# A change to a kernel

A Trainium2 kernel in raw Bass for eight cores. Each change is traced through the code before it is run; then its result is given, and at the end why.

## The inputs

From the reference program:

~~~python
D_MODEL = 1024
BATCH = 4
SEQ = 8192
DEPTH = 1
CHUNK = 64
MIX_WIDTH = D_MODEL
CONV_WIDTH = MIX_WIDTH // 2
CONV_GROUPS = 8
CONV_K = 3
GMLP_WIDTH = MIX_WIDTH - CONV_WIDTH
GMLP_HEADS = 8
GMLP_HEAD_DIM = GMLP_WIDTH // GMLP_HEADS
GMLP_BLOCK = 128
D_FF = 4 * D_MODEL
IN_PROJ = 3 * CONV_WIDTH + 2 * GMLP_WIDTH
EPS = 1e-6
kernel_name = "hybrid_conv_gmlp_parallel_block"
def setup_inputs(seed: int = 0) -> dict:
    key = jax.random.key(seed)
    ks = jax.random.split(key, 16)
    f32 = jnp.float32
    nrm = lambda k, shape, scale: (jax.random.normal(k, shape, f32) * scale)
    return {
        "x": jax.random.normal(ks[0], (BATCH, SEQ, D_MODEL), f32),
        "norm1_g": 1.0 + nrm(ks[1], (DEPTH, D_MODEL), 0.02),
        "w_in": nrm(ks[2], (DEPTH, D_MODEL, IN_PROJ), D_MODEL ** -0.5),
        "conv_w": nrm(ks[3], (DEPTH, CONV_WIDTH, CONV_K), CONV_K ** -0.5),
        "gmlp_ln_g": 1.0 + nrm(ks[4], (DEPTH, GMLP_WIDTH), 0.02),
        "gmlp_ln_b": nrm(ks[5], (DEPTH, GMLP_WIDTH), 0.02),
        "gmlp_ws": nrm(ks[6], (DEPTH, GMLP_HEADS, GMLP_BLOCK, GMLP_BLOCK), GMLP_BLOCK ** -0.5),
        "gmlp_bs": 1.0 + nrm(ks[7], (DEPTH, GMLP_HEADS, GMLP_BLOCK), 0.02),
        "out_norm_conv_g": 1.0 + nrm(ks[8], (DEPTH, CONV_WIDTH), 0.02),
        "out_norm_gmlp_g": 1.0 + nrm(ks[9], (DEPTH, GMLP_WIDTH), 0.02),
        "w_out": nrm(ks[10], (DEPTH, MIX_WIDTH, D_MODEL), MIX_WIDTH ** -0.5),
        "norm2_g": 1.0 + nrm(ks[11], (DEPTH, D_MODEL), 0.02),
        "w_up": nrm(ks[12], (DEPTH, D_MODEL, D_FF), D_MODEL ** -0.5),
        "w_down": nrm(ks[13], (DEPTH, D_FF, D_MODEL), D_FF ** -0.5),
        "final_g": 1.0 + nrm(ks[14], (D_MODEL,), 0.02),
    }
~~~

## The kernel

This version passes the check below. Parts that the changes do not touch are left out, as marked.

~~~python
import contextlib
import random
import numpy as np
import concourse.bass as bass
import concourse.mybir as mybir
from concourse.bass_utils import run_bass_kernel_spmd
F32 = mybir.dt.float32
BF16 = mybir.dt.bfloat16
F16 = mybir.dt.float16
ALU = mybir.AluOpType
AF = mybir.ActivationFunctionType
NCORES = 8
D = 1024
SEQ = 8192
BATCH = 4
TOK = SEQ * BATCH // NCORES
MT = 512
NMT = TOK // MT
NGRP = NMT // 2
EPS = 1e-6
NPRM = 52
HW = 32
KB = 1024
ENGS = ("pe", "act", "dve", "pool", "sp")
DMA_FIRST, DMA_LAT = 2.3, {"sp": 2.0, "act": 2.0, "pool": 3.5}
class Op:
    __slots__ = ("eng", "fn", "dma_key", "deps", "needs_inc", "sem", "semval", "waits", "idx", "occ", "dur",
                 "nbytes", "preds", "succs", "npred", "ready_t", "start", "finish", "key", "banks", "opens", "late",
                 "margin", "packet",
                 "fixed")
class Bank:
    def __init__(self, log):
        self.ops, self.left, self.phys = [], 0, None
        log.append(self)
    def __getitem__(self, ix):
        return Late(self, lambda t: t[ix])
    def keys(self):
        return [("ps", id(self))]
class Late:
    def __init__(self, bank, fn):
        self.bank, self.fn = bank, fn
    def rearrange(self, *a, **k):
        return Late(self.bank, lambda t: self.fn(t).rearrange(*a, **k))
    def ap(self):
        return self.fn(self.bank.phys)
def real(x):
    return x.ap() if isinstance(x, Late) else x
class Queues:
    def __init__(self, rate=310e3):
        self.rate, self.t, self.work = rate, DMA_FIRST, {"sp": [], "pool": [], "act": []}
    def drain(self, work, until):
# ... lines 52 to 65 left out
        return end
    def issue(self, eng, t, nbytes, weight):
        if t > self.t:
            self.drain(self.work, t)
            self.t = t
        self.work[eng].append([float(nbytes), weight])
        return self.drain({q: [list(x) for x in w] for q, w in self.work.items()}, 1e9)[eng] + DMA_LAT[eng]
class Sched:
    def __init__(self):
        self.ops = []
        self.last_w = {}
        self.readers = {}
        self.groups = {}
    def add(self, eng, fn, reads=(), writes=(), occ=0.1, dur=None, dma_key=None, nbytes=0, key=None, banks=(), margin=0.0,
            packet=1.0, group=None):
        op = Op()
        op.margin, op.packet = margin, packet
        op.eng, op.fn, op.dma_key, op.idx, op.nbytes = eng, fn, dma_key, len(self.ops), nbytes
        op.occ = occ
        op.dur = occ + 0.09 if dur is None else dur
        op.key, op.fixed = op.idx if key is None else key, key is not None
        op.banks = banks
        op.opens = None
        for b in banks:
            if not b.ops:
                op.opens = b
            b.ops.append(op)
            b.left += 1
        op.deps, op.needs_inc, op.sem, op.semval, op.waits = [], False, None, None, []
        deps = {}
        for k in reads:
            for w in self.last_w.get(k, ()):
                deps[id(w)] = w
        for k in writes:
            joins = group is not None and self.groups.get(k, (None, None))[0] == group
            for w in self.groups[k][1] if joins else list(self.last_w.get(k, ())) + self.readers.get(k, []):
                deps[id(w)] = w
        for k in reads:
            self.readers.setdefault(k, []).append(op)
        for k in writes:
            if group is not None and self.groups.get(k, (None, None))[0] == group:
                self.last_w[k].append(op)
                continue
            self.groups[k] = (group, list(self.last_w.get(k, ())) + self.readers.get(k, []))
            self.last_w[k] = [op]
            self.readers[k] = []
        deps.pop(id(op), None)
        op.deps = list(deps.values())
        self.ops.append(op)
        return op
# ... lines 116 to 186 left out
        def dur(o):
            return o.dur if o.dma_key is None else o.occ + o.nbytes / dma_rate + DMA_LAT[o.eng] + 2 * o.margin
# ... lines 189 to 212 left out
    def place(self, ops, phys, lat=0.12):
# ... lines 214 to 231 left out
        while True:
            best = None
            for e in ENGS:
# ... lines 235 to 238 left out
                def ready_at(o):
                    if o.opens is None:
                        return o.ready_t
                    if len(free) <= reserve and o.idx > unopened[min(3, len(unopened) - 1)]:
                        return 1e9
                    return max(o.ready_t, soon)
# ... lines 245 to 247 left out
                op = min((o for o in lst if ready_at(o) <= horizon), key=lambda o: (o.key, o.idx))
                if best is None or (horizon, op.idx) < best[0]:
                    best = ((horizon, op.idx), op)
            if best is None:
# ... lines 252 to 260 left out
            op.start = st
            occ = op.occ
            if op.eng == "pe":
                if st - t_free["pe"] > 3.0:
                    cold = 3.4
                if cold > 0:
                    occ *= 2
                    cold -= occ
            t_free[op.eng] = st + occ
            if op.dma_key is not None:
                op.finish = queues.issue(op.eng, st + op.occ, op.nbytes, op.packet) + op.margin
            else:
                op.finish = st + op.dur - op.occ + occ
            order.append(op)
            for b in op.banks:
# ... lines 276 to 285 left out
    def resolve(self):
        keys = []
        for op in self.ops:
            op.waits = [d for d in op.deps if not (d.eng == "pe" and op.eng == "pe")]
            for d in op.waits:
                d.needs_inc = True
# ... lines 292 to 326 left out
    def __init__(self, nc, base):
        self.nc, self.base = nc, base
    def buf(self, name, off, shape, dt):
        esz = 4 if dt == F32 else 2
        n = int(np.prod(shape))
        t = self.nc.alloc_sbuf_tensor_at(name, [128] + list(shape), dt, offset=self.base + off)
        return Buf(t, off, n * esz // shape[0])
class Buf:
    def __init__(self, t, off, stride):
        self.t, self.off, self.stride = t, off, stride
    def __getitem__(self, ix):
        return self.t[ix]
    def keys(self, i=0, n=1):
        a = self.off + i * self.stride
        b = self.off + (i + n) * self.stride
        return [("sb", p) for p in range(a // KB, (b + KB - 1) // KB)]
def build_program():
    nc = bass.Bass("TRN2", target_bir_lowering=False)
    S = Sched()
    def din(name, shape):
        return nc.dram_tensor(name, shape, F32, kind="ExternalInput").ap()
# ... lines 348 to 357 left out
    wo_d = din("wo", [2, 128, 4 * 1024])
    wup_d = din("wup", [16, 128, 2048])
    wdn_d = din("wdn", [2, 4, 128, 4096])
    oN = nc.dram_tensor("oN", [NMT, 4, 128, 1024], F32, kind="ExternalOutput").ap()
    x1_d = nc.dram_tensor("x1_s", [NMT, 4, 128, 1024], F32, kind="Internal").ap()
    h2_d = nc.dram_tensor("h2_s", [NMT, MT, 1024], F16, kind="Internal").ap()
    wsu_d = nc.dram_tensor("wsu_s", [16, 128, 3584], F16, kind="Internal").ap()
    wsd_d = nc.dram_tensor("wsd_s", [2, 4, 128, 8, 512], F16, kind="Internal").ap()
    es = contextlib.ExitStack()
    with es:
        base = (nc.sbuf_base + 1023) // 1024 * 1024
        ar = Arena(nc, base)
        PS = [es.enter_context(nc.psum_tensor(f"PS{i}", [128, MT], F32)) for i in range(8)]
        PRM = ar.buf("PRM", 0, [NPRM], F32)
        ONESD = ar.buf("ONESD", 256, [128], BF16)
        ONESE = ar.buf("ONESE", 512, [128], BF16)
        ONE1 = ar.buf("ONE1", 768, [64], F16)
        SMALL = ar.buf("SMALL", 1 * KB, [64], F32)
        BIAS = ar.buf("BIAS", 2 * KB, [4, 128], F32)
        WST = ar.buf("WST", 4 * KB, [8, 128], F16)
        EPST = SMALL[:, 0:1]
        LNS, LNR, WMEAN = SMALL[:, 4:8], SMALL[:, 8:12], SMALL[:, 16:24]
        SSX, SS1, SSF = SMALL[:, 36:40], SMALL[:, 40:44], SMALL[:, 48:56]
        o = 6
        WV = ar.buf("WV", o * KB, [8, 512], F16)
        WCXB = [ar.buf(f"WCXB{c}", (o + 8 + 6 * c) * KB, [8, 3, 128], F16) for c in range(4)]
        WU = ar.buf("WU", (o + 32) * KB, [8, 512], F16)
        DUMP = [ar.buf(f"DUMP{i}", (o + 40 + i) * KB, [MT], BF16) for i in range(2)]
        DUMPW = ar.buf("DUMPW", (o + 40) * KB, [2, MT], BF16)
        Z = ar.buf("Z", (o + 42) * KB, [4, 640], F32)
        YA = ar.buf("YA", (o + 52) * KB, [4, MT], F32)
        YB = ar.buf("YB", (o + 60) * KB, [4, MT], F32)
        SQ = [ar.buf(f"SQ{i}", (o + a) * KB, [4, MT], BF16) for i, a in enumerate((78, 68))]
        YN = ar.buf("YN", (o + 68) * KB, [7, 4, MT // 2], F16)
        HT = [ar.buf("HT0", (o + 126) * KB, [8, MT], F16), ar.buf("HT1", (o + 82) * KB, [8, MT], F16)]
        XQ = [ar.buf(f"XQ{i}", (o + a) * KB, [8, MT], BF16) for i, a in enumerate((126, 90))]
        PREP = [ar.buf(f"PREP{i}", (o + a) * KB, [7, 4, 128], F16) for i, a in enumerate((90, 97))]
        RS1 = [ar.buf(f"RS1{i}", (o + a) * KB, [MT], F32) for i, a in enumerate((78, 68))]
        HTK = [ar.buf(f"HTK{i}", (o + a) * KB, [2, MT], F16) for i, a in enumerate((104, 106, 108, 198))]
        RSX = ar.buf("RSX", (o + 104) * KB, [MT], F32)
        X = [ar.buf(f"X{i}", (o + a) * KB, [8, MT], F32) for i, a in enumerate((134, 110, 150))]
        STG = [ar.buf(f"STG{i}", (o + a) * KB, [4, MT], F32) for i, a in enumerate((134, 142, 182, 166, 174))]
        STC = [ar.buf(f"STC{i}", (o + a) * KB, [4, 3, 128], F32) for i, a in enumerate((134, 142, 182, 166, 174))]
        WO = ar.buf("WO", (o + 166) * KB, [7, 4, MT], F16)
        VH = ar.buf("VH", (o + 194) * KB, [4, MT], F16)
        RU = [ar.buf(f"RU{i}", (o + 8 * i) * KB, [7, 4, 128], F16) for i in range(6)]
        RD = [ar.buf(f"RD{i}", (o + 8 * i) * KB, [8, 512], F16) for i in range(6)]
        A2 = ar.buf("A2", (o + 48) * KB, [8, 7, MT], BF16)
        SN = [ar.buf(f"SN{i}", (o + a) * KB, [3, MT], F32) for i, a in enumerate((104, 142, 182))]
        SN4 = ar.buf("SN4", (o + 110) * KB, [MT], F32)
        DUMPF = ar.buf("DUMPF", (o + 112) * KB, [2, MT], BF16)
        H2 = ar.buf("H2", (o + 114) * KB, [7, 4, MT], F16)
        R = [ar.buf("RA", (o + 150) * KB, [8, MT], F32), ar.buf("RB", (o + 166) * KB, [8, MT], F32)]
        GFR = ar.buf("GFR", (o + 188) * KB, [2, MT], F32)
        assert base + (o + 200) * KB <= nc.sbuf_top
        XH = YB[:, 0, 0:8 * HW].rearrange("p (k j) -> p k j", k=8)
        RSH = YB[:, 1, 0:HW]
        CH = YB[:, 2, 0:4 * HW].rearrange("p (c j) -> p c j", c=4)
        ZH = YB[:, 3, 0:4 * HW].rearrange("p (c j) -> p c j", c=4)
        HQ = [ar.buf("HQ0", (o + 68) * KB, [8, HW], BF16), ar.buf("HQ1", (o + 69) * KB, [8, HW], F16)]
        SQH, HH = HQ[0][:, :, :], HQ[1][:, :, :]
        WSB = [ar.buf(f"WSB{i}", (o + 150 + 2 * i) * KB, [MT], F32) for i in range(3)]
        BSF = WSB[2][:, :].rearrange("p (c i) -> p c i", c=4)
        WSF = [WSB[i][:, :].rearrange("p (h i) -> p h i", h=4) for i in range(2)]
        G1, G2, GF, GCONV, GGM, GLN, BLN, CW = 0, 8, 16, 24, 28, 32, 36, 40
        CONST, ONES = [("const",)], [("const0",)]
        def pcol(b, k):
            return PRM[:, b + k:b + k + 1]
        rot = {}
        def nxt(name, n):
            v = rot.get(name, 0)
            rot[name] = (v + 1) % n
            return v
        banks = []
        def bank8():
            return Bank(banks)
        def pe(bank, mms, reads):
            def fn(e):
                ins = None
                for (o_, l, r, st, sp) in mms:
                    ins = e.matmul(real(o_), lhsT=l, rhs=r, start=st, stop=sp, skip_group_check=True)
                return ins
            occ = sum(max(r.shape[-1], 64) for (_o, _l, r, _s, _p) in mms) / 2370.0
            S.add("pe", fn, reads=reads, writes=bank.keys(), occ=occ, dur=occ + 0.2, banks=[bank])
        def act(out, in_, func, reads, writes, n=MT, **kw):
            aps = sum(1 for v in kw.values() if not isinstance(v, (int, float)))
            S.add("act", lambda e: e.activation(out=out, in_=real(in_), func=func, **kw), reads=reads, writes=writes,
                  occ=(n / 1.2 + 100 + 70 * aps) / 1000, dur=(n / 1.2 + 290 + 70 * aps) / 1000,
                  banks=[in_.bank] if isinstance(in_, Late) else [])
        def dve(fn, reads, writes, n=MT, rate=1, src=None):
            S.add("dve", fn, reads=reads, writes=writes, occ=(n / rate + 90) / 960,
                  dur=(n / rate + 237) / 960, banks=[src.bank] if isinstance(src, Late) else [])
        def tt(out, in0, in1, op, reads, writes, n=MT, rate=1):
            dve(lambda e: e.tensor_tensor(out=out, in0=real(in0), in1=in1, op=op), reads, writes, n, rate, in0)
        def stt(out, in0, scalar, in1, op0, op1, reads, writes, n=MT):
            dve(lambda e: e.scalar_tensor_tensor(out=out, in0=real(in0), scalar=scalar, in1=in1, op0=op0, op1=op1),
                reads, writes, n + 53, 1, in0)
        def scale(ap, col, keys, n):
            dve(lambda e: e.tensor_scalar(out=ap, in0=ap, scalar1=col, scalar2=None, op0=ALU.mult), keys + CONST,
                keys, n, 4)
        def dma(eng, out, in_, reads, writes, dkey, nbytes, key=None, margin=0.5, packet=1.0):
            S.add(eng, lambda e: e.dma_start(out=out, in_=in_), reads=reads, writes=writes, dma_key=dkey,
                  nbytes=nbytes, occ={"sp": 0.6, "act": 0.5, "pool": 1.0}[eng], key=key, margin=margin, packet=packet)
        def rstd(out_ap, bank, n, writes, in_ap=None, reads=None):
            act(out_ap, bank[:, 0:n] if in_ap is None else in_ap, AF.Ln,
                (bank.keys() if reads is None else reads) + ONES, writes, n=n, bias=EPST, scale=1.0)
            act(out_ap, out_ap, AF.Exp, writes, writes, n=n, scale=-0.5)
        def halve(q, n):
            h = n // 2
            tt(q[:, 0:h, :], q[:, 0:h, :], q[:, h:n, :], ALU.add, q.keys(0, n), q.keys(0, h), n=h * MT, rate=2)
        def warm(reads, n):
            bank = bank8()
            pe(bank, [(bank[:, 0:128], ONESD[:, :], ONESD[:, :], True, True)] * n, ONES + reads)
        def stats(src, q, n, ones, rows=2, first=False):
            bank = bank8()
            for j in range(0, n, 2):
                act(q[:, j:j + 2, :], src[:, j:j + 2, :], AF.Square, src.keys(j, 2), q.keys(j, 2), n=2 * MT)
            while n > rows:
                halve(q, n)
                n //= 2
            for i in range(0, n, 2):
                pe(bank, [(bank[:, :], ones[:, :], q[:, j, :], j == 0, j == n - 1) for j in (i, i + 1)],
                   q.keys(i, 2) + ONES)
                if first:
                    warm(q.keys(i, 2), 8 if i + 2 < n else 52)
            return bank
        def first(n=[-1000]):
            n[0] += 1
            return n[0]
        def load_x(m, chain=None):
            b = X[(m + 1) % 3]
            for j in range(4):
                after = [] if chain is None else chain[-3]
                landed = [("landed", "x", m, j)]
                dma("sp" if m < 3 else "pool", rows(b, j), xN[m, j], after, b.keys(2 * j, 2) + landed,
                    ("xl", m < 3, (m + 1) % 3, j),
                    4 * 128 * 2 * MT, key=first() if m < 3 else None, margin=0.5 if m < 2 else 4.0)
                if chain is not None:
                    chain.append(landed)
        def load_first(js):
            for j in js:
                src = xT[0, :, 2 * MT * j:2 * MT * (j + 1)].rearrange("p (k t) -> p k t", k=2)
                dma("sp", X[1][:, 2 * j:2 * j + 2, :], src, [], X[1].keys(2 * j, 2), ("xf", j), 4 * 128 * 2 * MT,
                    key=first())
        def rows(b, s):
            return b[:, 2 * s:2 * s + 2, :].rearrange("p a n -> p (a n)")
        def turn(out, in_, reads, writes, dkey, nbytes, group=None, margin=1.0):
            S.add("sp", lambda e: e.dma_start_transpose(out=out, in_=in_), reads=reads, writes=writes, dma_key=dkey,
                  nbytes=2.6 * nbytes, occ=0.6, margin=margin, packet=0.7, group=group)
        def squares(b, s, dump, acc, key):
            act(dump[:, :, :], b[:, 2 * s:2 * s + 2, :], AF.Square, b.keys(2 * s, 2), dump.keys(0, 2) + [key],
                n=2 * MT + 170, accum_out=acc)
        def rstd_rows(ap, n, reads, writes):
            act(ap, ap, AF.Ln, reads + ONES, writes, n=n, bias=EPST, scale=1.0 / D)
            act(ap, ap, AF.Exp, writes, writes, n=n, scale=-0.5)
        def normed_rows(b, s, col, reads, x=False):
            i = nxt("htx", 2) if x else 2 + nxt("hth", 2)
            if x:
                dve(lambda e: e.tensor_scalar(out=HTK[i][:, :, :], in0=b[:, 2 * s:2 * s + 2, :], scalar1=col,
                                              scalar2=None, op0=ALU.mult),
                    b.keys(2 * s, 2) + reads, HTK[i].keys(0, 2), n=2 * MT, rate=2)
            else:
                act(HTK[i][:, :, :], b[:, 2 * s:2 * s + 2, :], AF.Identity, b.keys(2 * s, 2) + reads,
                    HTK[i].keys(0, 2), n=2 * MT, scale=col)
            return i, HTK[i][:, :, :].rearrange("p a n -> p (a n)"), HTK[i].keys(0, 2)
        def x_stats(m):
            b = X[(m + 1) % 3]
            for s in range(4):
                squares(b, s, DUMPW, SSX[:, s:s + 1], ("ssx", s))
            keys = [("ssx", s) for s in range(4)]
            rstd_rows(SSX, 4, keys, keys)
        def load_h(m, chain):
            h = HT[m % 2]
            for k in range(0, 8, 4):
                landed = [("landed", "h", m, k)]
                dma("pool", h[:, k:k + 4, :], xT[m, :, MT * k:MT * (k + 4)].rearrange("p (k t) -> p k t", k=4),
                    chain[-3], h.keys(k, 4) + landed, ("hl", m % 2, k), 4 * 128 * 4 * MT,
                    key=first(), margin=1.0, packet=1.7)
                chain.append(landed)
        def x_norm(m):
            b, h = X[(m + 1) % 3], HT[m % 2]
            for s in range(4):
                i, ap, keys = normed_rows(b, s, SSX[:, s:s + 1], [("ssx", s)], True)
                turn(h[:, :, 128 * s:128 * s + 128], ap, keys, h.keys(0, 8), ("xt", i), 2 * 128 * 1024, group=("ht", m), margin=3.0)
        def normalize(out, src, rs, k0, n):
            tt(out[:, k0:k0 + n, :], src[:, k0:k0 + n, :],
               rs[:, :].unsqueeze(1).broadcast_to([128, n, MT]), ALU.mult, src.keys(k0, n) + rs.keys(),
               out.keys(k0, n), n=n * MT)
        def first_norm(m, bank):
            rs, src = (RS1[0], X[1]) if m == 0 else (RSX, HT[m % 2])
            rstd(rs[:, :], bank, MT, rs.keys())
            for k in range(0, 8, 2):
                normalize(HT[m % 2], src, rs, k, 2)
        def halo():
            act(SQH, XH, AF.Square, YB.keys(0), HQ[0].keys(), n=256)
            bank = bank8()
            pe(bank, [(bank[:, 0:HW], ONESD[:, :], SQH[:, k, :], k == 0, k == 7) for k in range(8)],
               HQ[0].keys() + ONES)
            rstd(RSH, bank, HW, YB.keys(1))
            tt(HH, XH, RSH.unsqueeze(1).broadcast_to([128, 8, HW]), ALU.mult, YB.keys(0, 2), HQ[1].keys(), n=8 * HW)
        def halo_c(c):
            w, bank = WCXB[c], bank8()
            pe(bank, [(bank[:, HW * j:HW * (j + 1)], w[:, k, j, :], HH[:, k, :], k == 0, k == 7)
                      for j in range(2) for k in range(8)], HQ[1].keys() + w.keys(0, 8))
            act(CH[:, c, :], bank[:, 0:HW], AF.Identity, bank.keys(), YB.keys(2), n=HW)
            tt(ZH[:, c, :], bank[:, HW:2 * HW], CH[:, c, :], ALU.mult, bank.keys() + YB.keys(2), YB.keys(3), n=HW)
            dve(lambda e: e.tensor_copy(out=Z[:, c, 126:128], in_=ZH[:, c, HW - 2:HW]), YB.keys(3), Z.keys(c), n=2)
        def stage_v(m):
            h = HT[m % 2]
# ... lines 567 to 581 left out
        def stage_conv(m, c):
            h, w = HT[m % 2], WCXB[c]
            bC, bX, bB = bank8(), bank8(), bank8()
            nk = 2 if m < 1 else 4
            for k0 in range(0, 8, nk):
                for j, bank in enumerate((bC, bX, bB)):
                    pe(bank, [(bank[:, :], w[:, k, j, :], h[:, k, :], k == 0, k == 7)
                              for k in range(k0, k0 + nk)], h.keys(k0, nk) + w.keys(k0, nk))
            act(Z[:, c, 128:640], bC[:, :], AF.Identity, bC.keys(), Z.keys(c))
            tt(Z[:, c, 128:640], bX[:, :], Z[:, c, 128:640], ALU.mult, bX.keys() + Z.keys(c), Z.keys(c))
            act(YA[:, c, :], Z[:, c, 128:640], AF.Identity, Z.keys(c) + CONST, YA.keys(c), scale=pcol(CW, 3 * c + 2))
            for i in (1, 0):
                stt(YA[:, c, :], Z[:, c, 126 + i:638 + i], pcol(CW, 3 * c + i), YA[:, c, :], ALU.mult, ALU.add,
                    Z.keys(c) + YA.keys(c) + CONST, YA.keys(c))
            tt(YA[:, c, :], bB[:, :], YA[:, c, :], ALU.mult, bB.keys() + YA.keys(c), YA.keys(c))
            act(Z[:, c, 126:128], Z[:, c, 638:640], AF.Identity, Z.keys(c), Z.keys(c), n=2)
        def stage_su(m, c):
            h = HT[m % 2]
            bS, bU = bank8(), bank8()
            pe(bS, [(bS[64 * hh:64 * hh + 64, t * 128:(t + 1) * 128],
                     VH[:, t, (2 * c + hh) * 64:(2 * c + hh + 1) * 64], WST[:, 2 * c + hh, :], True, True)
                    for t in range(4) for hh in range(2)], VH.keys(0, 4) + WST.keys(0, 8))
            pe(bU, [(bU[:, :], WU[:, k, c * 128:(c + 1) * 128], h[:, k, :], k == 0, k == 7) for k in range(8)],
               h.keys(0, 8) + WU.keys(0, 8))
            bias_b = BIAS[:, c, :].unsqueeze(1).broadcast_to([128, 4, 128])
            stt(YB[:, c, :].rearrange("p (t i) -> p t i", t=4), bS[:, :].rearrange("p (t i) -> p t i", t=4),
                pcol(GLN, c), bias_b, ALU.mult, ALU.add, bS.keys() + [("BIAS",)] + CONST, YB.keys(c))
            tt(YB[:, c, :], bU[:, :], YB[:, c, :], ALU.mult, bU.keys() + YB.keys(c), YB.keys(c))
        def y_norm(src, q, quads, rows):
            rs = RS1[SQ.index(q)]
            rstd(rs[:, :], stats(src, q, 4, ONESE, rows), MT, rs.keys())
            for i, quad in enumerate(quads):
                ts = slice(i * MT // 2, (i + 1) * MT // 2)
                tt(YN[:, quad, :, :], src[:, :, ts], rs[:, ts].unsqueeze(1).broadcast_to([128, 4, MT // 2]), ALU.mult,
                   src.keys(0, 4) + rs.keys(), YN.keys(quad), n=2 * MT)
        def out_proj(m):
            x = X[(m + 1) % 3]
            for u in range(2):
                def prod(bank, p, first, last):
                    a, b = p
                    pe(bank, [(bank[:, :], YN[:, b, k, 128 * u:128 * u + 128], WO[:, a, k, :], first and k == 0,
                               last and k == 3) for k in range(4)],
                       YN.keys(b) + WO.keys(a))
                def add(h, d_, bank):
                    j = 2 * (2 * h + u) + d_
                    tt(x[:, j, :], bank[:, :], x[:, j, :], ALU.add, bank.keys() + x.keys(j), x.keys(j))
                winograd(prod, add, 0, 1)
                for h in range(2):
                    s = 2 * h + u
                    squares(x, s, DUMPW if m + 1 < NMT else DUMPF, SS1[:, 2 * u + h:2 * u + h + 1], ("ss1", u, h))
                    dma("sp", x1_d[m, s], rows(x, s), x.keys(2 * s, 2), [("x1", m, s)], ("xs", (m + 1) % 3, s),
                        4 * 128 * 2 * MT, margin=3.0)
                keys = [("ss1", u, h) for h in range(2)]
                rstd_rows(SS1[:, 2 * u:2 * u + 2], 2, keys, keys)
                for h in range(2):
                    s = 2 * h + u
                    i, ap, hk = normed_rows(x, s, SS1[:, 2 * u + h:2 * u + h + 1], [("ss1", u, h)])
                    dma("act", h2_d[m, 128 * s:128 * s + 128, :], ap, hk, [("h2d", m, s)], ("hs", i), 2 * 128 * 1024)
        def wsum(p, n):
            tt(p[:, 4, :, :], p[:, 3, :, :], p[:, 2, :, :], ALU.add, p.keys(2, 2), p.keys(4), n=4 * n, rate=2)
            tt(p[:, 3:6:2, :, :], p[:, 0:1, :, :].broadcast_to([128, 2, 4, n]), p[:, 3:5, :, :], ALU.subtract,
               p.keys(0) + p.keys(3, 2), p.keys(3) + p.keys(5), n=8 * n, rate=2)
            tt(p[:, 6, :, :], p[:, 1, :, :], p[:, 5, :, :], ALU.add, p.keys(1) + p.keys(5), p.keys(6), n=4 * n, rate=2)
        def combine(p, dst, src, dkeys, reads, margin):
            i, lkey, skey = dkeys
            dma("pool", p[:, 0:4, :, :], src, reads,
                p.keys(0, 4), lkey, 4 * 128 * 2048, margin=margin, packet=1.7)
            wsum(p, 128)
            dma("sp", dst, p[:, :, :, :], p.keys(0, 7), [("ws", i)], skey, 2 * 128 * 3584, margin=5.0, packet=1.4)
        def prep(i, n):
            combine(PREP[n], wsu_d[i].rearrange("p (a k n) -> p a k n", a=7, k=4),
                    wup_d[i].rearrange("p (a k n) -> p a k n", a=4, k=4), (i, ("pl", n), ("ps", n)),
                    WO.keys(3) if i < 2 else [], 5.0)
        def half(i, pace):
            p, a, h = i // 8, (0, 1, 3, 2)[i // 2 % 4], i % 2
            dma("pool", wsd_d[p, a, 64 * h:64 * h + 64].rearrange("p q n -> p (q n)"), wdn_d[p, a, 64 * h:64 * h + 64],
                pace, [("wd", p, a, h)], ("wh", i % 4), 4 * 64 * 4096, margin=5.0, packet=1.7)
        P1, P2, P3, P4, P5, P6, P7 = (0, 3), (1, 4), (6, 1), (2, 6), (4, 2), (5, 5), (3, 0)
        RG = len(RU)
        LAST = (P1, P2, P5, P6, P3, P7, P4)
        ORDER = (P1, P2, P6, P7, P4, P5, P3)
        free = list(range(RG))
        cur = {}
        def load_w(n):
            s, kind = free.pop(0), plan[n]
            if kind[0] == "c":
                b, i = RU[s], kind[1]
                dma("pool", b[:, 0:4, :, :], wup_d[i].rearrange("p (a k n) -> p a k n", a=4, k=4), [], b.keys(0, 4),
                    ("wc", s), 4 * 128 * 2048, margin=4.0, packet=1.7)
                wsum(b, 128)
                dma("sp", wsu_d[i].rearrange("p (a k n) -> p a k n", a=7, k=4), b[:, :, :, :], b.keys(0, 7),
                    [("ws", i)], ("wt", s), 2 * 128 * 3584, margin=3.0, packet=1.4)
                return s
            if kind[0] == "u":
                b = RU[s]
                dma("sp", b[:, :, :, :], wsu_d[kind[1]].rearrange("p (a k n) -> p a k n", a=7, k=4), [("ws", kind[1])],
                    b.keys(0, 7), ("wl", s), 2 * 128 * 3584, margin=3.0, packet=1.4)
                return s
            b, (_, p, a) = RD[s], kind
            cur[a] = s
            def form(i, x, y, op):
                d, x, y = RD[cur[i]], RD[cur[x]], RD[cur[y]]
                for q in (0, 4):
                    tt(d[:, q:q + 4, :], x[:, q:q + 4, :], y[:, q:q + 4, :], op, x.keys(q, 4) + y.keys(q, 4),
                       d.keys(q, 4), n=4 * MT, rate=2)
            if kind[0] == "d":
                dma("sp", b[:, :, :], wsd_d[p, a], [("wd", p, a, h) for h in range(2)], b.keys(0, 8), ("wl", s),
                    2 * 128 * 4096, margin=3.0, packet=1.4)
            elif a == 4:
                form(4, 3, 2, ALU.add)
# ... lines 692 to 697 left out
        def tsum(v, kf, n, done=[]):
            tt(v(0, 3, 2), v(1, 3, 1), v(2, 4, 1), ALU.subtract, kf(1) + kf(2) + kf(3), kf(0) + kf(2), n=2 * n, rate=2)
            tt(v(5, 6, 1), v(2, 3, 1), v(1, 2, 1), ALU.subtract, kf(1) + kf(2), kf(5), n=n, rate=2)
            tt(v(6, 7, 1), v(4, 5, 1), v(5, 6, 1), ALU.add, kf(4) + kf(5), kf(6) + done, n=n, rate=2)
        def h2_part(g, h):
            m = 2 * g + h
            for kk in range(2):
                q = ((3, 2), (4, 1))[kk][h]
                turn(H2[:, q, :, :], h2_d[m, :, 512 * kk:512 * kk + 512], [("h2d", m, s) for s in range(4)], h2k(q),
                     ("h2t", q), 2 * 512 * 512, margin=4.0)
                for k in range(4):
                    scale(H2[:, q, k, :], pcol(G2, 4 * kk + k), h2k(q, k), MT)
        def h2_stage(g):
            h2_part(g, 0)
            h2_part(g, 1)
            h2_sums()
        def h2_sums():
            tsum(lambda i, j, d: H2[:, i:j:d, :, :], h2k, 4 * MT)
        def h2k(q, k=None):
            a = H2.off + q * 4 * KB
            return [("sb", p) for p in (range(a // KB, a // KB + 4) if k is None else [a // KB + k])]
        def a2k(q, j):
            return [("sb", (A2.off + (q * 7 + j) * KB) // KB)]
        def add_x1(g, h, s, pace):
            m, k = 2 * g + h, R[h].keys(2 * s, 2)
            S.add("pool", lambda e: e.dma_start(out=rows(R[h], s), in_=x1_d[m, s], accum_op=ALU.add),
                  reads=[("x1", m, s)] + pace + k, writes=k, dma_key=("rl", h, s), nbytes=6 * 128 * 2 * MT, occ=1.0,
                  margin=4.0)
        def banks_acd():
            return bank8(), bank8(), bank8()
        def up_unit(q, s):
            bA, bC, bD = banks_acd()
            w = RU[s]
            def prod(bank, p, first, last):
                a, b = p
                pe(bank, [(bank[:, :], w[:, a, k, :], H2[:, b, k, :], first and k == 0, last and k == 3)
                          for k in range(4)], h2k(b) + w.keys(a))
            A, C, Dk = bA.keys(), bC.keys(), bD.keys()
            sn = SN[nxt("sn", 3)]
            def add(i, bank):
                tt(sn[:, i, :], bank[:, :], sn[:, i, :], ALU.add, bank.keys() + sn.keys(i), sn.keys(i))
            def snap(i, bank):
                act(sn[:, i, :], bank[:, :], AF.Identity, bank.keys(), sn.keys(i))
            prod(bA, P1, True, False)
            snap(2, bA)
            prod(bD, P2, True, True)
            add(2, bD)
            prod(bC, P5, True, False)
            snap(0, bC)
            act(sn[:, 2, :], sn[:, 2, :], AF.Relu, sn.keys(2), sn.keys(2))
            prod(bA, P6, False, False)
            snap(1, bA)
            prod(bC, P3, False, True)
            add(1, bC)
            act(A2[:, q, 3, :], sn[:, 2, :], AF.Square, sn.keys(2), a2k(q, 3))
            prod(bA, P7, False, False)
            add(0, bA)
            prod(bA, P4, False, True)
            act(SN4[:, :], bA[:, :], AF.Relu, A, SN4.keys())
            act(A2[:, q, 4, :], SN4[:, :], AF.Square, SN4.keys(), a2k(q, 4))
            stt(A2[:, q, 1:3, :], sn[:, 0:2, :], 0.0, sn[:, 0:2, :], ALU.max, ALU.mult, sn.keys(0, 2),
                a2k(q, 1) + a2k(q, 2), n=2 * MT)
            tsum(lambda i, j, d: A2[:, q, i:j:d, :], lambda j: a2k(q, j), MT, [("up", q)])
        def winograd(prod, add, d1, d2):
            bA, bC, bD = banks_acd()
# ... lines 763 to 765 left out
            add(0, d1, bD)
            prod(bC, P5, True, False)
            add(1, d2, bC)
            prod(bA, P6, False, False)
            add(1, d1, bA)
            prod(bC, P3, False, True)
            add(1, d1, bC)
            prod(bA, P7, False, False)
            add(1, d2, bA)
            prod(bA, P4, False, True)
            add(0, d2, bA)
        def down(finish, turn_over, between, opens):
            chains = [{P1: bA, P6: bA, P7: bA, P4: bA, P2: bD, P5: bC, P3: bC}
                      for bA, bC, bD in (banks_acd() for _ in range(4))]
            adds = {P1: (0, 0), P2: (0, 0), P5: (1, 1), P6: (1, 0), P3: (1, 0), P7: (1, 1), P4: (0, 1)}
            def step(p, w, s, done=[]):
                a, b = p
                bank = chains[s][p]
                pe(bank, [(bank[:, :], A2[:, q, b, 128 * s:128 * s + 128], w[:, q, :], p in (P1, P2, P5) and q == 0,
                           p in (P2, P3, P4) and q == 7) for q in range(8)],
                   [x for q in range(8) for x in a2k(q, b)] + w.keys(0, 8))
                h, d_ = adds[p]
                b, j = R[h], 2 * s + d_
                if opens and p in (P1, P6, P7, P4):
                    act(b[:, j, :], bank[:, :], AF.Identity, bank.keys(), b.keys(j) + done)
                else:
                    tt(b[:, j, :], bank[:, :], b[:, j, :], ALU.add, bank.keys() + b.keys(j), b.keys(j) + done)
            if turn_over is not None:
                for p in ORDER[:5]:
                    n = cur[p[0]]
                    for s in range(4):
                        step(p, RD[n], s)
                        if p is P4:
                            gains(turn_over, 0, s)
                    free.append(n)
                    refill(1)
                ns = [cur[p[0]] for p in ORDER[5:]]
                for s in range(4):
                    for p, n in zip(ORDER[5:], ns):
                        step(p, RD[n], s, [("dn", s)])
                    piece(turn_over, 0, s, [("dn", s - 1)] if s else [])
                    gains(turn_over, 1, s)
                free.extend(ns)
                refill(2)
                return
            together = 7 if finish is None else 3
            for p in (ORDER if finish is None else LAST)[:together]:
                n = cur[p[0]]
                for s in range(4):
                    step(p, RD[n], s, [("pd", p)])
                free.append(n)
                refill(1)
                between(p)
            if finish is not None:
                ws = [RD[cur[p[0]]] for p in LAST[3:]]
                for s in range(4):
                    for p, w in zip(LAST[3:], ws):
                        step(p, w, s)
                    finish(s)
        def gains(g, h, s):
            squares(R[h], s, DUMPF, SSF[:, 2 * s + h:2 * s + h + 1], ("ssf", s, h))
            rstd_rows(SSF[:, 2 * s + h:2 * s + h + 1], 1, [("ssf", s, h)], [("ssf", s, h)])
        def piece(g, h, s, after):
            b = R[h]
            for d_ in range(2):
                j = 2 * s + d_
                stt(b[:, j, :], b[:, j, :], SSF[:, 2 * s + h:2 * s + h + 1], GFR[:, d_, :], ALU.mult, ALU.mult,
                    b.keys(j) + GFR.keys(d_) + [("ssf", s, h)] + after, b.keys(j))
            dma("sp", oN[2 * g + h, s], rows(b, s), b.keys(2 * s, 2), [("out", 2 * g + h, s)], ("os", h, s),
                4 * 128 * 2 * MT, margin=2.0)
        load_first(range(2))
        dma("sp", XH, xh, [], YB.keys(0), ("misc", 4), 128 * KB, key=first())
        dma("sp", PRM[:, :], prm_d, [], [("prm",)], ("misc", 0), 4 * 128 * NPRM, key=first())
        load_first(range(2, 4))
        x0 = X[1]
        gate = [x0.keys(2), x0.keys(4), x0.keys(6)]
        stage = [3, 4, 2, 0, 1]
        def wload(dst, src, name, nbytes):
            landed = [("landed",) + name]
            i = stage.pop(0)
            stage.append(i)
            dma("sp", dst[i], src, gate[-3], STG[i].keys(0, 4) + landed, ("w", i), nbytes, key=first())
            gate.append(landed)
            return i
        def consts(e):
            e.memset(ONESD[:, :], 1.0 / D)
            e.memset(ONESE[:, :], 1.0 / 512.0)
            e.memset(ONE1[:, :], 1.0)
            return e.memset(EPST, EPS)
        S.add("dve", consts, writes=[("const0",)], occ=0.6)
        dve(lambda e: e.tensor_copy(out=SMALL[:, 32:33], in_=EPST), [("const0",), ("prm",)], CONST, n=1)
        act(SMALL[:, 33:34], EPST, AF.Square, [("const0",)], [("table",)], n=1)
        halo()
        first_norm(0, stats(X[1], XQ[0], 8, ONESD, 8, True))
        def gain(out, in_, col, reads, writes, n):
            dve(lambda e: e.tensor_scalar(out=out, in0=in_, scalar1=col, scalar2=None, op0=ALU.mult),
                reads + CONST, writes, n, 2)
        wcxb = [wcxb_d[c].rearrange("p (k j n) -> p k j n", k=8, j=3) for c in range(4)]
        def load_c(c):
            for k in (0, 4):
                i = wload([b[:, :, :, :] for b in STC], wcxb[c][:, k:k + 4, :, :], ("c", c, k), 768 * KB)
                for k_ in range(4):
                    gain(WCXB[c][:, k + k_, :, :], STC[i][:, k_, :, :], pcol(G1, k + k_), STC[i].keys(k_),
                         WCXB[c].keys(k + k_), 384)
# ... lines 870 to 889 left out
        after = gate[-3]
        for i, (dst, src) in enumerate(((WSF[0], wst_d[:, 0:4, :]), (WSF[1], wst_d[:, 4:8, :]), (BSF, bsf_d))):
            dma("sp", dst, src, after, WSB[i].keys(), ("misc", i + 1), 256 * KB, key=first())
        for k in (0, 4):
            i = wload([b[:, :, :] for b in STG], wu_d[:, k:k + 4, :], ("u", k), 1024 * KB)
# ... lines 895 to 903 left out
        def bias():
            for h in range(2):
                dve(lambda e, h=h: e.tensor_copy(out=WST[:, 4 * h:4 * h + 4, :], in_=WSF[h]), WSB[h].keys(),
                    WST.keys(4 * h, 4))
            dve(lambda e: e.memset(WST[64:128, :, 0:64], 0.0), WST.keys(0, 8), WST.keys(0, 8))
            bank = bank8()
            pe(bank, [(bank[64 * hh:64 * hh + 64, c * 128:(c + 1) * 128], ONE1[:, :], WST[:, 2 * c + hh, :], True, True)
                      for c in range(4) for hh in range(2)], WST.keys(0, 8) + CONST)
            tt(BIAS[:, :, :], bank[:, :].rearrange("p (c i) -> p c i", c=4),
               PRM[:, BLN:BLN + 4].unsqueeze(2).broadcast_to([128, 4, 128]), ALU.mult, bank.keys() + CONST, [("BIAS",)])
            tt(BIAS[:, :, :], BIAS[:, :, :], BSF, ALU.add, [("BIAS",)] + WSB[2].keys(), [("BIAS",)])
        def late_loads():
            stage[:] = [0, 1, 2]
            for i, kk, mm in ((0, 0, 0), (1, 1, 0), (2, 1, 1), (3, 0, 1)):
                n = wload([b[:, :, :] for b in STG],
                          wo_d[kk].rearrange("p (k n) -> p k n", k=4)[:, :, MT * mm:MT * (mm + 1)], ("o", i), 1024 * KB)
                for k in range(4):
                    if i < 2:
                        gain(WO[:, i, k, :], STG[n][:, k, :], pcol(GCONV, 4 * kk + k), STG[n].keys(k), [WO.keys(i)[k]], MT)
                    else:
                        act(WO[:, i, k, :], STG[n][:, k, :], AF.Identity, STG[n].keys(k) + CONST, [WO.keys(i)[k]],
                            scale=pcol(GCONV, 4 * kk + k))
            wsum(WO, MT)
            load_x(0, gate)
            load_h(2, gate)
            load_x(1, gate)
            load_x(2, gate)
        slots = []
        plan = [i for g in range(NGRP) for p in range(2) for i in
                [("c" if g == 0 and p == 1 else "u", 8 * p + q) for q in range(8)] + [("d", p, a) for a in (0, 1, 3, 2)] +
                [("s", p, a) for a in (4, 5, 6)]]
        pos = {"n": 0}
        def use(n):
            return [slots.pop(0) for _ in range(n)]
        def refill(n):
            for _ in range(n):
                if pos["n"] < len(plan):
                    s = load_w(pos["n"])
                    if s is not None:
                        slots.append(s)
                    pos["n"] += 1
        def up(q):
            (s,) = use(1)
            up_unit(q, s)
            free.append(s)
            refill(1)
        def half_some(m, pace):
            if m >= 1 and pos["half"] < 10:
                half(pos["half"], pace)
                pos["half"] += 1
        def prep_some(m):
            if m >= 1 and pos["prep"] < 8:
                n = pos["prep"]
                prep(n, n % 2)
                pos["prep"] += 1
        pos["prep"] = pos["half"] = 0
        for m in range(NMT):
            last = m + 1 == NMT
            for c in range(1, 4):
                if m == 0:
                    if c == 1:
                        continue
                    halo_c(c)
                    if c == 2:
                        bias()
                if m != 1 or c >= 2:
                    stage_conv(m, c)
                if c == 2:
                    half_some(m, YA.keys(c))
            if m == 1:
                first_norm(2, stats(HT[0], XQ[1], 8, ONESD, 8))
            y_norm(YA, SQ[0], (3, 2), 2 if m else 4)
            if last:
                refill(4)
            for c in range(4):
                stage_su(m, c)
                if c == 2 or c == 0 and m == 2:
                    prep_some(m)
                if c == 3 and m in (4, 5, 6):
                    half_some(m, YB.keys(c))
            if last:
                h2_part(0, 1)
                h2_sums()
            if m == 0:
                late_loads()
            if 0 < m < NMT - 2:
                x_stats(m + 2)
            y_norm(YB, SQ[1], (4, 1), 2 if m else 4)
            tsum(lambda i, j, d: YN[:, i:j:d, :, :], lambda j: YN.keys(j), 2 * MT)
            if last:
                refill(2)
                up(0)
                up(1)
            else:
                stage_v(m + 1)
            if m == NMT - 2:
                h2_part(0, 0)
            if 0 < m < NMT - 2:
                x_norm(m + 2)
            for c in range(2 if m == 0 else 0):
                stage_conv(m + 1, c)
            out_proj(m)
            if not last and m > 0:
                stage_conv(m + 1, 0)
            if m + 3 < NMT:
                load_x(m + 3)
        dma("pool", GFR[:, :, :].rearrange("p a n -> p (a n)"), gfr_d, [], GFR.keys(0, 2), ("gf",), 4 * 128 * 1024)
        for g in range(NGRP):
            for p in range(2):
                for q in range(2 if g == 0 and p == 0 else 0, 8):
                    up(q)
                    if g == 0 and p == 0 and 2 <= q < 6:
                        half(8 + q, [("up", q)])
                    if p == 0 and g > 0 and q % 2 == 0:
                        piece(g - 1, 1, q // 2, [("up", q - 1)] if q else [])
                    if p == 1 and q % 2 == 0:
                        add_x1(g, 1, q // 2, [("up", q)])
                if p == 1 and g + 1 < NGRP:
                    h2_stage(g + 1)
                def finish(s):
                    for h in (1, 0):
                        gains(NGRP - 1, h, s)
                        piece(NGRP - 1, h, s, [])
                ends = g == NGRP - 1 and p == 1
                def between(p_):
                    if g == 0 and p == 0 and p_ in (P2, P6):
                        half({P2: 14, P6: 15}[p_], [("pd", p_)])
                    if p == 0 and p_ in (P4, P5, P3):
                        for s in {P4: (0,), P5: (1, 2), P3: (3,)}[p_]:
                            add_x1(g, 0, s, [("pd", p_)])
                down(finish if ends else None, g if p == 1 and not ends else None, between, p == 0)
        S.schedule(PS)
        dma_keys = S.resolve()
        eng_sems = {e_: es.enter_context(nc.semaphore(f"sem_{e_}")) for e_ in ENGS}
        dma_sems = {k: es.enter_context(nc.semaphore("dma_" + "_".join(str(x) for x in k))) for k in dma_keys}
        S.assign(eng_sems, dma_sems)
        block = es.enter_context(nc.Block())
        @block.tensor
        def _(e):
            S.emit("pe", e)
        @block.scalar
        def _(e):
            S.emit("act", e)
        @block.vector
        def _(e):
            S.emit("dve", e)
        @block.gpsimd
        def _(e):
            S.emit("pool", e)
        @block.sync
        def _(e):
            S.emit("sp", e)
            for k in dma_sems:
                if k[0] == "os":
                    e.wait_ge(dma_sems[k], S.final_dma[k])
    return nc
_CACHE = {}
def _host_inputs(inp):
# ... lines 1062 to 1064 left out
    def cols(v, n):
        return f(v).reshape(n, 128).T
# ... lines 1067 to 1100 left out
    for c in range(NCORES):
        b, half = c // 2, c % 2
        t0 = half * TOK
        xc = x[b, t0:t0 + TOK, :]
        xh = np.zeros((HW, D), np.float32)
        if half == 1:
            xh[HW - 2:HW] = x[b, t0 - 2:t0, :]
        m = dict(shared)
# ... lines 1109 to 1113 left out
def kernel(**inputs):
    if "nc" not in _CACHE:
        _CACHE["nc"] = build_program()
    nc = _CACHE["nc"]
    maps = _host_inputs(inputs)
    res = run_bass_kernel_spmd(nc, maps, core_ids=list(range(NCORES)))
    out = np.empty((BATCH, SEQ, D), np.float32)
    for c in range(NCORES):
        b, half = c // 2, c % 2
        out[b, half * TOK:(half + 1) * TOK, :] = np.asarray(res.results[c]["oN"]).reshape(TOK, D)
    return out
~~~

## The check

Each version is built for the chip and then run in the instruction-level simulator with its race detector on. The run must end, and the outputs must be finite and agree with the reference within bounds. A version can fail by a data race, a semaphore race, a deadlock, NaN or inf, wrong values, a read of memory that it has not written, or a refusal by the build. The simulator fills memory that was never written with NaN and refuses most reads of bytes that still belong to an earlier tile. The race detector takes semaphore waits and drains, with what follows from them, as order. Queue order serves between TensorE's matmuls and transposes, except in the row-tile case below; on another engine it does not order a compute instruction's write after an earlier compute instruction's read, whatever the distance. It also counts as data races, when nothing orders them, two engines on one PSUM bank and 32-partition quadrant, reads included; two matmuls from different row tiles of one tiling mode into one bank and quadrant; and two Pool instructions in which different Q7 cores both read or both write the same 16 partitions, the cores being counted from each operand's start partition. A wait on an engine's compute instruction covers its earlier compute instructions. Most reads of SBUF or PSUM bytes last written under another tensor's name are refused, padding included.

## Change 1, to the kernel above

~~~diff
--- before.py
+++ after.py
@@ -391,9 +391,9 @@
         YN = ar.buf("YN", (o + 68) * KB, [7, 4, MT // 2], F16)
         HT = [ar.buf("HT0", (o + 126) * KB, [8, MT], F16), ar.buf("HT1", (o + 82) * KB, [8, MT], F16)]
         XQ = [ar.buf(f"XQ{i}", (o + a) * KB, [8, MT], BF16) for i, a in enumerate((126, 90))]
-        PREP = [ar.buf(f"PREP{i}", (o + a) * KB, [7, 4, 128], F16) for i, a in enumerate((90, 97))]
+        PREP = [ar.buf(f"PREP{i}", (o + a) * KB, [7, 4, 128], F16) for i, a in enumerate((90,))]
         RS1 = [ar.buf(f"RS1{i}", (o + a) * KB, [MT], F32) for i, a in enumerate((78, 68))]
-        HTK = [ar.buf(f"HTK{i}", (o + a) * KB, [2, MT], F16) for i, a in enumerate((104, 106, 108, 198))]
+        HTK = [ar.buf(f"HTK{i}", (o + a) * KB, [2, MT], F16) for i, a in enumerate((104, 106, 98, 108, 198, 100, 102))]
         RSX = ar.buf("RSX", (o + 104) * KB, [MT], F32)
         X = [ar.buf(f"X{i}", (o + a) * KB, [8, MT], F32) for i, a in enumerate((134, 110, 150))]
         STG = [ar.buf(f"STG{i}", (o + a) * KB, [4, MT], F32) for i, a in enumerate((134, 142, 182, 166, 174))]
@@ -503,7 +503,7 @@
             return b[:, 2 * s:2 * s + 2, :].rearrange("p a n -> p (a n)")
         def turn(out, in_, reads, writes, dkey, nbytes, group=None, margin=1.0):
             S.add("sp", lambda e: e.dma_start_transpose(out=out, in_=in_), reads=reads, writes=writes, dma_key=dkey,
-                  nbytes=2.6 * nbytes, occ=0.6, margin=margin, packet=0.7, group=group)
+                  nbytes=2.6 * nbytes, occ=0.6, margin=margin, packet=0.2, group=group)
         def squares(b, s, dump, acc, key):
             act(dump[:, :, :], b[:, 2 * s:2 * s + 2, :], AF.Square, b.keys(2 * s, 2), dump.keys(0, 2) + [key],
                 n=2 * MT + 170, accum_out=acc)
@@ -511,7 +511,7 @@
             act(ap, ap, AF.Ln, reads + ONES, writes, n=n, bias=EPST, scale=1.0 / D)
             act(ap, ap, AF.Exp, writes, writes, n=n, scale=-0.5)
         def normed_rows(b, s, col, reads, x=False):
-            i = nxt("htx", 2) if x else 2 + nxt("hth", 2)
+            i = nxt("htx", 3) if x else 3 + nxt("hth", 4)
             if x:
                 dve(lambda e: e.tensor_scalar(out=HTK[i][:, :, :], in0=b[:, 2 * s:2 * s + 2, :], scalar1=col,
                                               scalar2=None, op0=ALU.mult),
@@ -648,14 +648,14 @@
                 p.keys(0, 4), lkey, 4 * 128 * 2048, margin=margin, packet=1.7)
             wsum(p, 128)
             dma("sp", dst, p[:, :, :, :], p.keys(0, 7), [("ws", i)], skey, 2 * 128 * 3584, margin=5.0, packet=1.4)
-        def prep(i, n):
-            combine(PREP[n], wsu_d[i].rearrange("p (a k n) -> p a k n", a=7, k=4),
-                    wup_d[i].rearrange("p (a k n) -> p a k n", a=4, k=4), (i, ("pl", n), ("ps", n)),
-                    WO.keys(3) if i < 2 else [], 5.0)
+        def prep(i, pace):
+            combine(PREP[0], wsu_d[i].rearrange("p (a k n) -> p a k n", a=7, k=4),
+                    wup_d[i].rearrange("p (a k n) -> p a k n", a=4, k=4), (i, ("pl",), ("ps",)), pace, 5.0)
         def half(i, pace):
             p, a, h = i // 8, (0, 1, 3, 2)[i // 2 % 4], i % 2
-            dma("pool", wsd_d[p, a, 64 * h:64 * h + 64].rearrange("p q n -> p (q n)"), wdn_d[p, a, 64 * h:64 * h + 64],
-                pace, [("wd", p, a, h)], ("wh", i % 4), 4 * 64 * 4096, margin=5.0, packet=1.7)
+            dst = wsd_d[p, a, 64 * h:64 * h + 64].rearrange("p (u q) n -> u p (q n)", u=2)
+            dma("pool", dst, wdn_d[p, a, 64 * h:64 * h + 64].rearrange("p (u n) -> u p n", u=2),
+                pace, [("wd", p, a, h)], ("wh", i % 4), 4 * 64 * 4096, margin=5.0, packet=2.0)
         P1, P2, P3, P4, P5, P6, P7 = (0, 3), (1, 4), (6, 1), (2, 6), (4, 2), (5, 5), (3, 0)
         RG = len(RU)
         LAST = (P1, P2, P5, P6, P3, P7, P4)
@@ -947,16 +947,13 @@
             up_unit(q, s)
             free.append(s)
             refill(1)
-        def half_some(m, pace):
-            if m >= 1 and pos["half"] < 10:
-                half(pos["half"], pace)
-                pos["half"] += 1
-        def prep_some(m):
-            if m >= 1 and pos["prep"] < 8:
-                n = pos["prep"]
-                prep(n, n % 2)
-                pos["prep"] += 1
-        pos["prep"] = pos["half"] = 0
+        def early(m):
+            pace = [("x1", m, 1)]
+            for kind in EARLY[m]:
+                pos[kind] += 1
+                (prep if kind == "p" else half)(pos[kind] - 1, pace)
+        EARLY = ["", "ph", "php", "ph", "php", "phhh", "phhh", ""]
+        pos["p"] = pos["h"] = 0
         for m in range(NMT):
             last = m + 1 == NMT
             for c in range(1, 4):
@@ -968,8 +965,6 @@
                         bias()
                 if m != 1 or c >= 2:
                     stage_conv(m, c)
-                if c == 2:
-                    half_some(m, YA.keys(c))
             if m == 1:
                 first_norm(2, stats(HT[0], XQ[1], 8, ONESD, 8))
             y_norm(YA, SQ[0], (3, 2), 2 if m else 4)
@@ -977,10 +972,6 @@
                 refill(4)
             for c in range(4):
                 stage_su(m, c)
-                if c == 2 or c == 0 and m == 2:
-                    prep_some(m)
-                if c == 3 and m in (4, 5, 6):
-                    half_some(m, YB.keys(c))
             if last:
                 h2_part(0, 1)
                 h2_sums()
@@ -1007,6 +998,7 @@
                 stage_conv(m + 1, 0)
             if m + 3 < NMT:
                 load_x(m + 3)
+            early(m)
         dma("pool", GFR[:, :, :].rearrange("p a n -> p (a n)"), gfr_d, [], GFR.keys(0, 2), ("gf",), 4 * 128 * 1024)
         for g in range(NGRP):
             for p in range(2):
~~~

### Trace

1. Hunks in order (offsets in KiB above `o`).
- `PREP`: one buffer, [90,97); `PREP1` at 97 is gone.
- `HTK`: seven 2 KiB buffers at 104, 106, 98, 108, 198, 100, 102.
- `turn`: `packet` 0.7 to 0.2.
- `normed_rows`: x slots 0..2, h slots 3..6; DMA keys `("xt", i)`, `("hs", i)`.
- `prep`: always `PREP[0]`, keys `("pl",)`, `("ps",)`, reads `pace` in place of `WO.keys(3)`.
- `half`: both access patterns become `u p n` with u=2; `packet` 2.0.
- `early(m)` and `EARLY` replace `half_some` and `prep_some`; pace is `("x1", m, 1)`.
- Three hunks remove the old calls; the last adds `early(m)` at the end of each trip.

2. Space and overlap. `PREP0` is 7·4·128·2 = 7168 bytes, [90,97). HTK slots: 0 [104,106), 1 [106,108), 2 [98,100), 3 [108,110), 4 [198,200), 5 [100,102), 6 [102,104). They are disjoint from each other and from `PREP0`. The top stays at 200, so the assert is unchanged. Other tenants of 90..104 are `XQ1` [90,98) and, in the second phase, `A2` [48,104). `RSX` lies on slot 0, `SN0` on [104,110). Every buffer is 1 KiB aligned, so `keys` gives exact pages, and `add` draws read-after-write, write-after-write and write-after-read edges on those pages in program order.

3. Does a new HTK slot overwrite live data of another name? `XQ1` is written and read inside `first_norm(2, stats(HT[0], XQ[1], ...))` at m=1 and ends at 98, so it touches no slot. `RSX` is written and read there too; slot 0 is first written by `x_norm(3)` later in m=1, after those reads. Previously `out_proj(0)` used 108 and 198; now it uses slots 3, 4, 5, 6 = 108, 198, 100, 102, none on `RSX`.

4. `A2` against slots 5 and 6. At m=7, `up(0)` and `up(1)` come before `out_proj(7)`. `A2[:, q]` has stride 7 KiB: q=0 is [48,55), q=1 is [55,62). Slots 2, 5 and 6 lie in q=7, [97,104), written by `up(7)` after the loop. `SN0`, used in `up(0)` at m=7 and again in `up(3)`, overlaps slot 3 at row 2; `snap(2, bA)` rewrites that row under its own name before `add(2, bD)` reads it.

5. Slot rotation. `x_norm(m+2)` runs for m=1..5, four calls each: slots 0,1,2,0 at m=1; 1,2,0,1 at m=2; 20 calls, the last at 19 mod 3 = 1. `out_proj` takes 3,4,5,6 on every trip. Each slot is written whole, `HTK[i][:, :, :]`, before the DMA reads it. Can two DMAs on one key be in flight? The next write of `HTK[i]` depends on the earlier DMA as a reader, and the next DMA of that key depends on that write, so one key carries one transfer at a time.

6. Counts in `EARLY`. p: 0+1+2+1+2+1+1+0 = 8, so i=0..7. h: 0+1+1+1+1+3+3+0 = 10, so i=0..9. The later calls `half(8 + q)` for q=2..5 give 10..13, and `between` gives 14 and 15. All sixteen halves are written. `NMT` = 4096/512 = 8 matches the eight entries. `pos` gains "p" and "h" beside "n".

7. Is each `("ws", i)` written in program order before its read? `plan` begins u0..u7. The first `refill(4)` is in m=7. Prep indices: m=1: 0; m=2: 1, 2; m=3: 3; m=4: 4, 5; m=5: 6; m=6: 7. All precede m=7, so `last_w` holds the store when `load_w` reads `("ws", kind[1])`. The `("wd", 0, a, h)` keys, halves 0..7, are written by m=6 (m=5 gives 4, 5, 6; m=6 gives 7, 8, 9), before the "d" entries, which start at plan index 8.

8. Single `PREP[0]`. At m=2, "php": prep 1 loads rows 0:4, `wsum` writes 3..6, the store reads `p.keys(0, 7)`. Prep 2's load writes `p.keys(0, 4)`, so it waits for that store as a reader; `wsum` reads the load's pages and so follows it. The chain load, sum, store, load serialises keys `("pl",)` and `("ps",)`. The dropped `WO.keys(3)` read only paced preps 0 and 1; prep 0's order after `XQ1` comes from pages 90..96 and remains. `("x1", m, 1)` is written in `out_proj(m)` at u=1, h=0, before `early(m)`.

9. `half` access patterns. `wsd_d[p, a, 64h:64h+64]` is [64,8,512]; `p (u q) n -> u p (q n)` with u=2 gives q=4 and [2,64,2048], element offset u·2048 in a row of 4096. The source [64,4096] gives [2,64,2048] with the same offsets. The mapping is unchanged and each destination element is named once. Both sides are DRAM, so the partition rule for SBUF patterns does not arise. The fp32 to fp16 cast is issued from pool, which the Trainium skill, "DMA: Bandwidth & Descriptors", names as the queue for casts. That page also says the engine count follows the outermost dim: 2 here, with all 16 engines still posting on the software path. That costs speed only.

10. Shared key `("wh", i % 4)`. The same page warns that two DMAs in flight on one semaphore can satisfy each other's wait. Pairs on one key: 0,4,8,12; 1,5,9,13; 2,6,10,14; 3,7,11,15. No data edge joins halves, since each writes its own `("wd", p, a, h)`. Within one trip the keys differ: 4,5,6 give 0,1,2; 7,8,9 give 3,0,1. Across trips 4 and 8, 5 and 9 are now one trip apart. Are they ordered? The lines that set increments and waits per key are in `resolve`, `assign` and `emit`, which are left out. Printed lines show no wait on half i before the "d" loads after m=7, in either version, so the first waits on these keys come with several transfers already issued. The change alters spacing, not that structure, and the printed lines show no new ambiguous wait.

11. Deadlock? All `deps` that `add` draws point to earlier ops in program order. `packet` feeds only `queues.issue`, the timing model, which moves the issue order; `place` and `schedule` are mostly left out. `turn` stays on "sp" alone, one transposing stream. Four more DMA keys for HTK less two for PREP... in numbers: +1 "xt", +2 "hs", −2 PREP, net one more semaphore.

12. Weighing. No fault is certain from the printed lines. The riskiest new access is slots 2, 5 and 6 on the bytes of `A2[:, 7]`, closed by the page keys in `HTK[i].keys(0, 2)` and `a2k`, followed by the single `PREP[0]`, closed by `p.keys(0, 7)` on the store. A semaphore race on `("wh", i % 4)` or a refusal of the three-dim casting DMA remain possible but unshown. The forecast is a pass.

Verdict before the run: it passes the check (chance of passing: 85 in 100).

### Result

The version failed with a semaphore race.

~~~text
SemaphoreRace: Pool (I-12127) increments semaphore 171:dma_wh_3 from 32 to 48 and is not ordered after SP (I-12521)'s wait for it >= 32, which can be met by Pool (I-12119) (incremented it to 32) and also by this update: on hardware the wait may pass after either.
~~~

## Trying a fix

Step 10 looked at the shared key but cleared it. Halves 3, 7, 11 and 15 raise `dma_wh_3`, so Pool I-12119 is half 7 (to 32) and I-12127 is half 11 (32 to 48). SP I-12521 is the load of `wsd_d[0, 2]`, waiting for half 7. Half 11 waits only for `("up", 3)`; that load is added in `up(5)`. Nothing printed orders half 11 after that wait or after half 7's increment. The move into `early` likely set it off: half 7 now follows prep 7, whereas preps 6 and 7 used to follow it and were summed on DVE before `up(3)`. Each half must wait for the previous one on its key. A written token in `half` supplies this for all four keys, without more semaphores.

~~~diff
--- before.py
+++ after.py
@@ -656,5 +656,5 @@
             dst = wsd_d[p, a, 64 * h:64 * h + 64].rearrange("p (u q) n -> u p (q n)", u=2)
             dma("pool", dst, wdn_d[p, a, 64 * h:64 * h + 64].rearrange("p (u n) -> u p n", u=2),
-                pace, [("wd", p, a, h)], ("wh", i % 4), 4 * 64 * 4096, margin=5.0, packet=2.0)
+                pace, [("wd", p, a, h), ("wh", i % 4)], ("wh", i % 4), 4 * 64 * 4096, margin=5.0, packet=2.0)
         P1, P2, P3, P4, P5, P6, P7 = (0, 3), (1, 4), (6, 1), (2, 6), (4, 2), (5, 5), (3, 0)
         RG = len(RU)
~~~

`add` now draws a write-after-write edge from half i-4 to half i, and `resolve` drops only PE-to-PE edges at the printed filter. Pool therefore waits for 32 before half 11 can add 48, which makes the SP wait unambiguous; the other keys follow alike. All edges point backwards, so no cycle arises, and no space or semaphore is added. The altered schedule, left-out wait pruning or another race hidden behind this one remain risks. Chance of passing: 83 in 100.

The patched version passed the check.

The run confirms that the patched version is free of reported races; it was not run on a chip. The token cures the fault in `half`, the one place that uses these keys, and gives up overlap between halves i-4 and i. "Pool I-12119 is half 7" rests on the left-out `assign` and is only likely. "before half 11 can add 48" is wrong: it adds 16, reaching 48. "Each half must wait for the previous one on its key" is stricter than the rule: an order after the waits that count the earlier half would serve too. Blaming the lost place before preps 6 and 7 is unproven.

## Why change 1 failed

A count that a wait did not include is safe when it is ordered after that wait, or after the increments that the wait did include. Here the second order was lost.

In the passing kernel `pace` gave it. Half 7 read `YA.keys(c)` at m=6, c=2, so `add` made the write `act(YA[:, c, :], ...)` at m=7 wait for its completion. `y_norm` then wrote `YN` quad 3, pages [74,76), and the `tsum` op that writes `("up", 3)` overwrites page 75. Half 11, paced by that token, therefore followed half 7's completion. The place of preps 6 and 7 on Pool was not needed for this.

The new pace `("x1", m, 1)` is never written again, so that chain is gone.

The Trainium skill, "DMA: Bandwidth & Descriptors", reports stale reads on trn2 when a later transfer's early completions fill a shared count, so a chip is exposed if half 7 lands late (not run).

The trace in hindsight. Step 10 named the key and the rule, then dismissed them: "Printed lines show no wait on half i before the "d" loads after m=7, in either version" and "The change alters spacing, not that structure". Both are false, and so is the close of that sentence, "the printed lines show no new ambiguous wait". The step treated `pace` as timing only and never listed the waits that left with `half_some`.

In `add`, every writer of a key that joins no open `group` depends on `self.readers.get(k, [])`. The old paces `YA.keys(c)` and `YB.keys(c)` are pages rewritten later, so halves 0 to 9 each had a completion wait before the next use of their key. How pairs 10/14 and 11/15 passed before is not shown by the printed lines; the patched version draws an edge for them too.

Step 1: two hunks remove calls, not three. Step 2: `ONESD`, `ONESE` and `ONE1` are not 1 KiB aligned; the buffers that the step weighs are. Step 11: three more HTK keys, not four; the net of one holds.

To carry over. When a change swaps the pacing read of a DMA whose completion semaphore is shared by several transfers, check whether the old key was rewritten later and so forced a completion wait. Then find, for each consecutive pair on that semaphore, what orders the later increment after the earlier completion, or else after every wait that counts the earlier one but not the later.
